# A change to a kernel

A Trainium2 kernel in raw Bass. Each change is traced through the code before it is run; then its result is given, and at the end why.

## The inputs

From the reference program:

~~~python
D_MODEL = 1024
BATCH = 1
SEQ = 512
DEPTH = 2
N_A = DEPTH // 2
N_B = DEPTH - N_A
RET_HEADS = 4
RET_QK_DIM = D_MODEL // RET_HEADS
RET_V_DIM = 2 * RET_QK_DIM
RET_V_TOTAL = RET_HEADS * RET_V_DIM
RET_CHUNK = 128
A_IN_WIDTH = 2 * D_MODEL + 2 * RET_V_TOTAL
SWA_HEAD_DIM = 64
SWA_Q_HEADS = D_MODEL // SWA_HEAD_DIM
SWA_KV_HEADS = SWA_Q_HEADS // 8
SWA_GROUP = SWA_Q_HEADS // SWA_KV_HEADS
SWA_Q_WIDTH = SWA_Q_HEADS * SWA_HEAD_DIM
KV_WIDTH = SWA_KV_HEADS * SWA_HEAD_DIM
WINDOW = 128
BLOCK = 128
REL_BUCKETS = 32
REL_MAX_DIST = 128
EPS = 1e-6
DEPTH_2 = 1
D_MIX = D_MODEL
MLA_HEADS = 4
MLA_NOPE = 128
MLA_ROPE = 64
MLA_QK = MLA_NOPE + MLA_ROPE
MLA_V = 128
MLA_Q_LORA = 384
MLA_KV_LORA = 256
DIFF_HEADS = 4
DIFF_DQK = 64
DIFF_DV = 2 * DIFF_DQK
IN_MLA = MLA_Q_LORA + MLA_KV_LORA + MLA_ROPE
IN_DIFF_Q = DIFF_HEADS * 2 * DIFF_DQK
IN_DIFF_V = DIFF_HEADS * DIFF_DV
IN_COLS = IN_MLA + 2 * IN_DIFF_Q + IN_DIFF_V
ROPE_THETA = 10000.0
Q_BLOCK = 128
RMS_EPS = 1e-6
def setup_inputs(seed=0):
    out = dict(first_inputs(seed))
    for name, value in second_inputs(seed + 1).items():
        if name != "x":
            out[name + "_2"] = value
    return out
def setup_inputs(seed=0):
    import zlib
    import numpy as np
    out = dict(_drawn_inputs(seed))
    spreads = {}
    factors = {'kv_norm_g': 8.0,
     'k_norm_g': 8.0,
     'b_norm_g': 8.0,
     'b_q_norm_g': 8.0,
     'b_sinks': 6.701,
     'ada_b_2': 4.533,
     'norm1_g_2': 8.0,
     'mla_q_lat_g_2': 22.472,
     'mla_w_q_up_2': 5.953,
     'mla_kv_lat_g_2': 24.598,
     'mla_w_kv_up_2': 3.583,
     'mla_q_g_2': 25.12,
     'mla_k_g_2': 8.0,
     'diff_q_g_2': 64.0,
     'diff_k_g_2': 64.0,
     'diff_lq1_2': 64.0,
     'diff_lk1_2': 64.0,
     'diff_lq2_2': 200.0,
     'diff_lk2_2': 8.0,
     'diff_subln_g_2': 200.0,
     'norm2_g_2': 8.0,
     'peer_w_q_2': 3.006,
     'peer_sub_keys_2': 3.026,
     'peer_u_2': 3.343,
     'peer_v_2': 3.0}
    for name, (base, spread) in spreads.items():
        noise = np.random.default_rng([zlib.crc32(name.encode()), seed]).standard_normal(out[name].shape)
        drawn = base * np.exp(spread * noise) if base else spread * noise
        out[name] = __import__('jax').numpy.asarray(drawn.astype(out[name].dtype))
    for name, factor in factors.items():
        out[name] = (out[name] * factor).astype(out[name].dtype)
    return out
~~~

## The kernel

This version passes the check below. Parts that the changes do not touch are left out, as marked.

~~~python
from collections import namedtuple
from contextlib import ExitStack
import numpy as np
import concourse.bass as bass
from concourse import mybir
F32 = mybir.dt.float32
U32 = mybir.dt.uint32
F32R = mybir.dt.float32r
F16 = mybir.dt.float16
ALU = mybir.AluOpType
ACT = mybir.ActivationFunctionType
AX = mybir.AxisListType
P = 128
T = 512
NT = T // P
D = 1024
KD = D // P
NB = 8
BANK = 512
RET_H = 4
RET_K = KD * 2
SWA_H, SWA_D, SWA_KV = 16, 64, 2
SWA_W = 2 * P
MLA_H, NOPE, ROPE = 4, 128, 64
Q_LAT, KV_LAT = 384, 256
DIFF_H = 4
HALF = ROPE // 2
PEER_H, NKEYS, TOPK = 8, 128, 16
WHOLE = TOPK // 2
SUMS = WHOLE * TOPK + TOPK - WHOLE
SLOTS = PEER_H * TOPK
GATHERED = 2
DENSE = NT - GATHERED
DT = DENSE * P
PAIR = 2
STEPS = NKEYS // PAIR
REGIONS = 4
RKEYS = NKEYS // REGIONS
RSTEPS = STEPS // REGIONS
# ... lines 40 to 42 left out
GATE_SCALE = 2.0 ** 15
NE = DENSE
HEAD_STEPS = STEPS // PEER_H
BLOCK = SLOTS * 2 * GATHERED // STEPS
HEAD_SLOTS = GATHERED * TOPK
# ... lines 48 to 51 left out
LOWEST = -3.0e38
# ... lines 53 to 55 left out
PIECE = 1024
NPIECE = 4
NEXPERTS = 15
NRING = 8
# ... lines 60 to 70 left out
    ROWS[_name] = (_at, _n)
NROWS = sum(n for _, n in ROWS.values())
ADA_ORDER = [0, 1, 2, 3, 6, 7, 8, 9, 4, 5, 10, 11]
# ... lines 74 to 79 stand in the diff
class Jobs:
    def __init__(self):
# ... lines 82 to 92 stand in the diff
        return self.place[key]
def plan_jobs():
    jobs = Jobs()
# ... lines 96 to 113 left out
    for half in range(2):
# ... lines 115 to 140 left out
    for half in range(2):
# ... lines 142 to 183 left out
    for half in range(2):
        for t in range(NT):
            jobs.add("c_out", half, t)
# ... lines 187 to 204 stand in the diff
    units = []
    for n in range(2):
        units += [Unit(("b_in", n, t), "q", 0, 8, SWA_D) for t in range(NT)]
# ... lines 208 to 216 left out
def network(nc, ins, out):
    jobs, att_units = plan_jobs()
# ... lines 219 to 227 left out
    pieces = []
    def cut(name, src, width, kt, kind, last=None, count=None):
        n = src.shape[1] // (width * kt)
        return [Piece(name + (p,), src[:, p * kt * width:(p + 1) * kt * width], kt, kind,
                      last if kind == "plain" or p == n - 1 else None) for p in range(n)]
# ... lines 233 to 247 left out
    for n, src in enumerate([ins["c_in0"], ins["c_in1"]] + [ins["c_in2"][n] for n in range(3)]):
        pieces += cut(("c_in", n), src, C_CHUNKS[n], 2, "split", ("c_in", n, NT - 1))
    pieces += cut(("q_up", 0), ins["w_q_up"], 768, 1, "plain", ("q_rope", NT - 1))
    pieces += cut(("kv_up", 0), ins["w_kv_up"], 1024, 1, "plain", ("v_up", NT - 1))
# ... lines 252 to 258 stand in the diff
    c_ahead = {n: split_at["c_in", n, 3] + 1 + NPIECE for n in range(4)}
    counted = {piece.name: n + 1 for n, piece in enumerate([x for x in splits if x.last is None])}
    with ExitStack() as ctx:
        address = {}
        def sb(name, shape, dt=F32):
            address[name] = (nc.sbuf_base + 31) // 32 * 32
            return ctx.enter_context(nc.sbuf_tensor(name, shape, dt))
        def sem(name):
            return ctx.enter_context(nc.semaphore(name))
        xres = sb("xres", [P, NT, D])
        ring = sb("ring", [P, 3 * NPIECE * PIECE])
        hT = sb("hT", [P, KD, T])
        work = sb("work", [P, 24576])
# ... lines 272 to 277 left out
        iota = sb("iota", [P, NKEYS])
        consts = sb("consts", [P, NROWS + 2 * NT * HALF + P + 8 * 16])
        rows = consts[:, 0:NROWS]
        ident = sb("ident", [P, P])
# ... lines 282 to 287 left out
        modcol = sb("modcol", [P, 6, KD])
# ... lines 289 to 291 left out
        ps = ctx.enter_context(nc.psum_tensor("ps", [P, NB, BANK], F32))
        def parts(name, of, at, *dims):
            n = int(np.prod(dims))
            v = nc.alloc_sbuf_tensor_at(name, [P, n], F32R, offset=address[of] + 4 * at)
            return v[:].rearrange("p (a b) -> p a b", b=dims[-1]) if len(dims) == 2 else v[:]
        def W(at, *dims):
            n = int(np.prod(dims))
            v = work[:, at:at + n]
            if len(dims) == 2:
                v = v.rearrange("p (a b) -> p a b", b=dims[1])
            elif len(dims) == 3:
                v = v.rearrange("p (a b c) -> p a b c", b=dims[1], c=dims[2])
            elif len(dims) == 4:
                v = v.rearrange("p (a b c d) -> p a b c d", b=dims[1], c=dims[2], d=dims[3])
            return v
# ... lines 307 to 309 left out
        def row(name):
            at, n = ROWS[name]
            return rows[:, at:at + n]
# ... lines 313 to 319 stand in the diff
                "c_out": parts("o_hi_c", "work", 4096, KD, T)}
        o_lo = {"a_out": parts("o_lo_a", "work", 8192, RET_K, T), "b_out": parts("o_lo_b", "work", 8192, KD, T),
                "c_out": parts("o_lo_c", "work", 10240, KD, T)}
# ... lines 323 to 345 left out
        c_qnT, c_qrT, c_knT = W(1024, MLA_H, T), W(3072, 2, T), W(14336, MLA_H, T)
        c_qrr = [W(7680, 256), W(7936, 256), W(24064, 256), W(24320, 256)]
        c_s = W(4096, 8, BANK)
# ... lines 349 to 355 stand in the diff
            v=W(11264, 2, NE, TOPK), idxf=W(11392 + b * 2 * EK, 2, NE, TOPK), idx=W(11584, 2, NE, TOPK).bitcast(U32),
            pos=W(11680, 3, EK).bitcast(U32), posf=W(11840 + b * 2 * EK, 2, EK),
            past=W(12032, EK)) for b in range(2)]
        eq_place = lambda v, at: v[:, at:at + EK * TOPK].rearrange("p (k a) -> p k a", a=TOPK)
        pick_eq = [[eq_place(work, 10240), eq_place(tables, 0)],
# ... lines 361 to 372 stand in the diff
        LateRanking = namedtuple("LateRanking", "rank eq sums sel")
        def late_places(place):
# ... lines 375 to 387 left out
        d_h2 = tables[:, 2048:4096].rearrange("p (t d) -> p t d", d=D)
        grid = W(0, RSTEPS, RSTEPS, PAIR * BATCH).rearrange("p x y (j t) -> p x y j t", t=BATCH)
        u_ring, v_ring = W(16384, 2, PAIR, KD, P), W(20480, 2, PAIR, D)
        twins = lambda v: v.bitcast(F16).rearrange("p (g n t) -> p g n t", g=BATCH // TWIN, t=TWIN)
        wide_iota = consts[:, 0:NKEYS * TWIN // 2].bitcast(F16).rearrange("p (i t) -> p i t", t=TWIN)
# ... lines 393 to 399 stand in the diff
        w_high = sem("w_high")
        w_split = sem("w_split")
# ... lines 402 to 409 stand in the diff
        const_loaded = sem("const_loaded")
        ret_loaded = sem("ret_loaded")
# ... lines 412 to 419 left out
        xn_done = sem("xn_done")
# ... lines 421 to 464 left out
        route_e = sem("route_e")
        routed = sem("routed")
        placed = sem("placed")
        pick_step = sem("pick_step")
        picked = sem("picked")
        keys_loaded = sem("keys_loaded")
        x_kept = sem("x_kept")
        x_back = sem("x_back")
        late_step = sem("late_step")
        late_placed = sem("late_placed")
        late_exp = sem("late_exp")
# ... lines 476 to 482 stand in the diff
        hot_ready = sem("hot_ready")
        spread_summed = sem("spread_summed")
        spread_kept = sem("spread_kept")
        u_done = sem("u_done")
# ... lines 487 to 489 left out
        g_loaded = [sem(f"g_loaded{r}") for r in range(NEXPERTS)]
# ... lines 491 to 498 left out
        def full(eng, *key):
            b, use = jobs(*key)
            eng.wait_ge(bank_full[b], use + 1)
            return ps[:, b, :]
        def taken(ins_, *key):
            ins_.then_inc(bank_free[jobs(*key)[0]], 1)
        def drained(eng, *key):
            b, use = jobs(*key)
            eng.wait_ge(bank_free[b], use + 1)
        def raw(*name):
            c = place[name]
            n = pieces[c].src.shape[1]
            at = c % NPIECE * PIECE
            return ring[:, at:at + n].rearrange("p (k c) -> p k c", k=pieces[c].kt)
        def arrived(eng, *name):
            c = place[name]
            eng.wait_ge(piece_loaded[c % NPIECE], 16 * (c // NPIECE + 1))
        def high_low(*name):
            q = split_at[name]
            n = splits[q].src.shape[1]
            return [v[q % NPIECE][:, 0:n].rearrange("p (k c) -> p k c", k=splits[q].kt) for v in (w_hi, w_lo)]
# ... lines 520 to 528 left out
        def _(sp):
            for t in range(NT):
                sp.dma_start(xres[:, t, :], ins["x"][t * P:(t + 1) * P, :]).then_inc(x_loaded[t], 16)
                if t == 0:
                    sp.dma_start(ident[:], ins["ident"]).then_inc(const_loaded, 16)
                    sp.dma_start(cols[:], ins["cols"]).then_inc(const_loaded, 16)
            for c, piece in enumerate(pieces):
                name = piece.name
                if name == ("a_in", 1, 0):
                    sp.dma_start(trigA, ins["trig_a"]).then_inc(ret_loaded, 16)
                    sp.dma_start(decay, ins["decay"]).then_inc(ret_loaded, 16)
                if c >= NPIECE:
                    before = pieces[c - NPIECE]
                    if before.kind == "ada":
                        sp.wait_ge(ada_step, KD * before.name[1] + 2 * before.name[2] + 2)
                    elif before.kind == "split":
                        sp.wait_ge(w_split, split_at[before.name] + 1)
# ... lines 546 to 548 left out
                sp.dma_start(ring[:, at:at + piece.src.shape[1]], piece.src).then_inc(piece_loaded[c % NPIECE], 16)
                if name == ("pq", 0, 0):
                    full(sp, "mT", KD - 1)
                    sp.dma_start(keys[:], ins["sub_keys"].rearrange("p (a n) -> p a n", n=NKEYS)).then_inc(keys_loaded, 16)
                if name == ("a_out", 1, 0):
                    drained(sp, "ret_s", RET_H - 1, NT - 1)
                    sp.dma_start(gates, ins["gate_b"]).then_inc(gate_bias, 16)
# ... lines 556 to 562 stand in the diff
                sp.dma_start(u_ring[:, b, :, :, :].rearrange("p j k i -> p (j k i)").unsqueeze(1),
                             u_rows[:, bass.ds(n, 1), :]).then_inc(u_loaded[b], 16)
            def load_v(n, b):
# ... lines 566 to 571 stand in the diff
                load_v(n, n)
            for n in range(2):
                sp.wait_ge(u_done, n + 1)
                load_u(n + 2, n)
            with sp.Fori(1, STEPS // 2 - 1) as turn:
                for b in range(2):
                    n = turn * 2 + b
                    sp.wait_ge(v_done, n - 1)
                    load_v(n, b)
                    sp.wait_ge(u_done, n + 1)
                    load_u(n + 2, b)
            for n in range(STEPS - 2, STEPS):
                sp.wait_ge(v_done, n - 1)
                load_v(n, n % 2)
            for t in range(NT):
                sp.wait_ge(out_ready, t + 1)
                sp.dma_start(out[t * P:(t + 1) * P, :], xres[:, t, :]).then_inc(stored, 16)
            sp.wait_ge(x_kept, 16 * NT)
            sp.wait_ge(stored, 16 * NT)
            sp.wait_ge(row_loaded, 16 * 7)
            sp.wait_ge(gate_bias, 16)
        @block.tensor
        def _(pe):
            opened = [0]
            def start(*key):
                assert jobs.number[key] == opened[0], key
                opened[0] += 1
                b, use = jobs(*key)
                if use:
                    pe.wait_ge(bank_free[b], use)
                return ps[:, b, :]
            def end(mm, *key):
                mm.then_inc(bank_full[jobs(*key)[0]], 1)
# ... lines 605 to 877 left out
            for k in range(KD):
                src = c_om if k < 4 else c_od
                transposes(("mT", k), lambda t: src[t][:, (k % 4) * P:(k % 4 + 1) * P],
# ... lines 881 to 928 stand in the diff
                for t in range(BATCH):
                    for part in range(PARTS):
# ... lines 931 to 943 stand in the diff
                for j in range(PAIR):
                    for t in range(DENSE):
                        for half in range(2):
                            mm = pe.matmul(ps[:, 2 * t + half, :],
                                           tmp[:, s, j * DT + t * P:j * DT + (t + 1) * P],
# ... lines 949 to 973 stand in the diff
                dense_u(n, 32)
            for q in range(REGIONS):
# ... lines 976 to 985 left out
        def _(dve):
            def stream_norm(n, xn, t):
                dve.wait_ge(rr_done, NT * n + t + 1)
                dve.tensor_scalar(xn[:, t, :], xres[:, t, :], stat[:, 2, t:t + 1], None, ALU.mult).then_inc(xn_done, 1)
# ... lines 990 to 1029 left out
            def ada_out(n):
                part, half = ADA_ORDER[n] // 2, ADA_ORDER[n] % 2
# ... lines 1032 to 1050 left out
            taken(dve.tensor_scalar(bias_mask, bias_mask, float(SWA_D ** 0.5), None, ALU.mult), "bias", 0)
# ... lines 1052 to 1335 left out
            def att_scores(n):
# ... lines 1337 to 1339 left out
                for c in range(1 if kind == "m" else 2):
# ... lines 1341 to 1345 left out
                    taken(dve.tensor_tensor_reduce(
                        out=c_s[:, sl, 0:N], in0=o[:, 0:N], in1=mask,
                        scale=float((NOPE + ROPE) ** -0.5 if kind == "m" else ROPE ** -0.5), scalar=LOWEST,
# ... lines 1349 to 1406 left out
            for k in range(KD):
# ... lines 1408 to 1412 left out
                else:
                    taken(dve.scalar_tensor_tensor(lo, o, lam[:, 6:7], hi, ALU.mult, ALU.subtract), "mT", k)
# ... lines 1415 to 1430 stand in the diff
                def __call__(self, ins_):
                    ins_.then_inc(self.semaphore, 1)
                    self.done += 1
                def settle(self):
                    dve.wait_ge(self.semaphore, self.done)
# ... lines 1436 to 1450 left out
            def rank_keys(step, r, n, src):
                both = [(p, t) for p in range(2) for t in range(n)]
                top16(step, src, [r.scr[:, a, :] for a in range(2 * n)], [r.v[:, p, t, :] for p, t in both],
                      [r.idx[:, p, t, :] for p, t in both])
                step(dve.tensor_copy(r.idxf[:], r.idx[:]))
                wide = [P, n, WHOLE, TOPK]
                step(dve.tensor_tensor(r.cand[:, :, 0:WHOLE * TOPK].rearrange("p t (a b) -> p t a b", b=TOPK),
                                       r.v[:, 0, :, 0:WHOLE].unsqueeze(3).to_broadcast(wide),
                                       r.v[:, 1].unsqueeze(2).to_broadcast(wide), ALU.add))
                step(dve.tensor_tensor(r.cand[:, :, WHOLE * TOPK:SUMS], r.v[:, 0, :, WHOLE:TOPK],
                                       r.v[:, 1, :, 0:1].to_broadcast([P, n, TOPK - WHOLE]), ALU.add))
                step.settle()
# ... lines 1463 to 1479 left out
            def one_hot_place(step, r, n, a, eq):
                step(dve.tensor_tensor(eq, r.posf[:, a, :].unsqueeze(2).to_broadcast([P, n * TOPK, TOPK]),
                                       iota[:, 0:TOPK].unsqueeze(1).to_broadcast([P, n * TOPK, TOPK]), ALU.is_equal))
# ... lines 1483 to 1489 left out
            def late_piece(h, piece):
# ... lines 1491 to 1548 left out
                else:
# ... lines 1550 to 1555 left out
                    dve.sem_inc(late_placed, 1)
            for h in range(PEER_H):
                r = early[h % 2]
                for p in range(2):
# ... lines 1560 to 1575 stand in the diff
            step.settle()
            step(dve.tensor_tensor(g_all, g_all, r_sum[:, 0, :].unsqueeze(2).to_broadcast(by_head), ALU.subtract))
            step.settle()
# ... lines 1579 to 1585 stand in the diff
            step(dve.reciprocal(r_sum[:, 1, :], r_sum[:, 0, :]))
            step.settle()
# ... lines 1588 to 1597 stand in the diff
            o = full(dve, "pairs", 2)
            split = Steps(gate_part)
# ... lines 1600 to 1603 left out
            taken(dve.tensor_copy(gT[1], g_rest), "pairs", 2)
            for i in range(3):
                drained(dve, "pairs", i)
            step.settle()
            dve.wait_ge(iota_ready, 1)
            def one_hots(region, m):
# ... lines 1610 to 1615 left out
                dve.tensor_tensor(hot_j[s][1], of(jT, RKEYS), numbers(region * RKEYS, RKEYS),
                                  ALU.is_equal).then_inc(hot_step, 1)
                dve.tensor_tensor(hot_i[s], of(iT, NKEYS), numbers(0, NKEYS), ALU.is_equal)
                dve.wait_ge(hot_step, m + 1)
                for part in range(PARTS):
                    last = dve.tensor_tensor(hot_j[s][part], hot_j[s][1], of(gT[part], RKEYS), ALU.mult)
# ... lines 1622 to 1627 stand in the diff
                    u, k = block * BLOCK // TOPK, block * BLOCK % TOPK + r
                    n = (h * HEAD_STEPS + block) * BLOCK + r
                    e = n % NEXPERTS
                    dve.wait_ge(g_loaded[e], 16 * (n // NEXPERTS + 1))
                    dve.tensor_tensor_reduce(out=experts[e], in0=experts[e], in1=d_h2[:, u, :],
                                             scale=1.0, scalar=0.0, op0=ALU.mult, op1=ALU.add,
                                             accum_out=r_a[:, h, u, k:k + 1]).then_inc(g_used, 1)
            def head_coefs(h):
                dve.wait_ge(late_exp, GATHERED * (h + 1))
# ... lines 1637 to 1643 left out
            def gather_v(h, block):
                for r in range(BLOCK):
# ... lines 1646 to 1648 left out
                    dve.wait_ge(g_loaded[e], 16 * (n // NEXPERTS + 1))
                    dve.wait_ge(g_used, n + 1 - GATHERED)
# ... lines 1651 to 1698 left out
        def _(act):
# ... lines 1700 to 1707 left out
            def high_parts(end):
                while split_n[0] < min(end, len(splits)):
                    q = split_n[0]
                    piece = splits[q]
                    if q >= NPIECE:
                        used(act, splits[q - NPIECE])
                    arrived(act, *piece.name)
                    n = piece.src.shape[1]
                    at = place[piece.name] % NPIECE * PIECE
                    act.activation(w_hi[q % NPIECE][:, 0:n], ring[:, at:at + n], ACT.Copy).then_inc(w_high, 1)
                    split_n[0] += 1
# ... lines 1719 to 1796 left out
            for n in range(NT + 1):
                if n >= 1:
                    q = n - 1
                    for i in range(1, 8, 2):
# ... lines 1801 to 1803 left out
                        src = o.rearrange("p (m c) -> p m c", m=2)
# ... lines 1805 to 1822 left out
            for k in range(KD):
                o = full(act, "xT_c", k)
                act.activation(x_hi[:, k, :], o, ACT.Identity, scale=modcol[:, 1, k:k + 1],
                               bias=modcol[:, 0, k:k + 1]).then_inc(x_high, 1)
# ... lines 1827 to 1882 left out
            for k in range(KD):
                o = full(act, "mT", k)
                if k < 4:
# ... lines 1886 to 1929 stand in the diff
                act.wait_ge(spread_summed, m + 3)
                act.activation(dst, ps[:, 6 + s, :].rearrange("p (t n j) -> p n j t", n=RSTEPS, j=PAIR), ACT.Copy,
                               scale=1.0 / GATE_SCALE).then_inc(spread_kept, 1)
            def gelu(n):
                act.wait_ge(u_done, n + 1)
                if n >= 2:
# ... lines 1936 to 1945 stand in the diff
                    act.activation(g_late[:, h, u, :], g_late[:, h, u, :], ACT.Exp,
                                   accum_out=e_sum[:, h, u:u + 1]).then_inc(late_exp, 1)
            for n in range(STEPS):
# ... lines 1949 to 1962 left out
                if n == STEPS - HEAD_STEPS:
                    act.wait_ge(late_scored, PEER_H)
                    for t in range(NT):
                        act.dma_start(xres[:, t, :], ins["x_kept"][t * P:(t + 1) * P, :]).then_inc(x_back, 16)
        @block.gpsimd
        def _(pool):
# ... lines 1969 to 1992 left out
            def low_parts(end):
                while split_n[0] < min(end, len(splits)):
                    q = split_n[0]
                    piece = splits[q]
                    n = piece.src.shape[1]
                    at = place[piece.name] % NPIECE * PIECE
                    pool.wait_ge(w_high, q + 1)
                    pool.tensor_tensor(w_lo[q % NPIECE][:, 0:n], ring[:, at:at + n], w_hi[q % NPIECE][:, 0:n],
                                       ALU.subtract).then_inc(w_split, 1)
                    split_n[0] += 1
# ... lines 2003 to 2027 left out
            for u in range(DIFF_H * NT):
# ... lines 2029 to 2032 left out
                                   ALU.min, ALU.mult).then_inc(od_ms, 1)
                pool.wait_ge(od_ms, 2 * u + 1)
# ... lines 2035 to 2049 stand in the diff
                width = TOPK // 2
                while width:
                    steps_done += len(halves)
                    pool.wait_ge(pick_step, steps_done)
                    for a in halves:
                        if width > 1:
                            pool.tensor_tensor(eq[a][:, :, :, 0:width], eq[a][:, :, :, 0:width],
                                               eq[a][:, :, :, width:2 * width], ALU.add).then_inc(pick_step, 1)
                        else:
                            pool.tensor_tensor(r_sel[:, a, :, h, :], eq[a][:, :, :, 0], eq[a][:, :, :, 1],
                                               ALU.add).then_inc(picked, 1)
# ... lines 2061 to 2067 stand in the diff
                    for k in range(HEAD_SLOTS):
                        slot = (2 * h + phase) * HEAD_SLOTS + k
# ... lines 2070 to 2075 stand in the diff
                            experts[slot % NEXPERTS], None, table,
                            bass.IndirectOffsetOnAxis(ap=eidx[:, h, u, at:at + 1], axis=0)
                        ).then_inc(g_loaded[slot % NEXPERTS], 16)
# ... lines 2079 to 2084 left out
def shape_constants():
    f = np.float32
    c = {"ident": np.eye(P, dtype=f)}
    half = np.arange(P, dtype=f)
# ... lines 2089 to 2157 left out
def build(nc, arrays):
    ins = {n: nc.dram_tensor(f"in_{n}", v.shape, F32, kind="ExternalInput").ap() for n, v in arrays.items()}
    ins["x_kept"] = nc.dram_tensor("x_kept", [T, D], F32, kind="Internal").ap()
    ins["bias_rows"] = nc.dram_tensor("bias_rows", [P, SWA_H, 384], F32, kind="Internal").ap()
# ... lines 2162 to 2166 left out
    inputs = {n: np.asarray(v) for n, v in inputs.items()}
# ... lines 2168 to 2172 left out
~~~

## The check

Each version is built for the chip and then run in the instruction-level simulator with its race detector on. The run must end, and the outputs must be finite and agree with the reference within bounds. A version can fail by a data race, a semaphore race, a deadlock, NaN or inf, wrong values, a read of memory that it has not written, or a refusal by the build. The simulator fills memory that was never written with NaN and refuses most reads of bytes that still belong to an earlier tile.

## Change 1, to the kernel above

~~~diff
--- before.py
+++ after.py
@@ -74,6 +74,7 @@
 ADA_IN_A = 8
 ADA_LAG = 2
 ATT_LAG = 4
+LATE_FIRST = 10
 ATT_SLOTS = 8
 C_CHUNKS = {0: Q_LAT, 1: KV_LAT + ROPE, 2: BANK, 3: BANK, 4: BANK}
 Ranking = namedtuple("Ranking", "scr cand cscr eq v idxf idx pos posf past")
@@ -82,11 +83,12 @@
         self.number, self.place = {}, {}
         self.turn, self.uses = 0, [0] * NB
     def add(self, *key):
-        b = self.turn % NB
+        self.put(self.turn % NB, *key)
+        self.turn += 1
+    def put(self, b, *key):
         self.number[key] = len(self.number)
         self.place[key] = b, self.uses[b]
         self.uses[b] += 1
-        self.turn += 1
     def skip(self, banks):
         self.turn += banks
     def __call__(self, *key):
@@ -187,18 +189,22 @@
     for k in range(KD):
         jobs.add("xT_d", k)
     for f in range(2 * PEER_H + 1):
-        if f == 0:
-            jobs.add("pqT", 0)
-            jobs.add("pqT", 1)
-        elif 2 <= f < 2 * PEER_H:
+        if f < 2 * PEER_H:
             jobs.add("pqT", f)
         if f >= 1:
             jobs.add("peer_s", f - 1)
-        if f == 2 * PEER_H - 2:
-            for i in range(GATHERED * 2):
-                jobs.add("h2", i)
-    for i in range(3):
-        jobs.add("pairs", i)
+    for i in range(GATHERED * 2):
+        jobs.add("h2", i)
+    for f in range(LATE_FIRST):
+        jobs.add("pqL", f)
+        if f >= 1:
+            jobs.add("peer_l", f - 1)
+    for i, b in enumerate((4, 5, 1)):
+        jobs.put(b, "pairs", i)
+    for f in range(LATE_FIRST, 2 * PEER_H + 1):
+        if f < 2 * PEER_H:
+            jobs.put(f % 2, "pqL", f)
+        jobs.put(2 + f % 2, "peer_l", f - 1)
     return jobs, units
 Unit = namedtuple("Unit", "key what at heads width")
 def plan_headnorms():
@@ -252,7 +258,9 @@
     for n in range(2):
         pieces += cut(("c_out", n), ins["c_w_out"][n], BANK, 2, "split", ("c_out", n, NT - 1))
     for f in range(2 * PEER_H):
-        pieces += cut(("pq", f), ins["peer_w_q"][f], P, KD, "split", ("pqT", f))
+        pieces += cut(("pq", f), ins["peer_w_q"][f], P, KD, "plain", ("pqT", f))
+    for f in range(2 * PEER_H):
+        pieces += cut(("pql", f), ins["peer_w_q"][f], P, KD, "plain", ("pqL", f))
     place = {piece.name: c for c, piece in enumerate(pieces)}
     splits = [piece for piece in pieces if piece.kind == "split"]
     split_at = {piece.name: q for q, piece in enumerate(splits)}
@@ -313,7 +321,6 @@
         w_hi = [parts(f"w_hi{q}", "ring", (NPIECE + 2 * q) * PIECE, PIECE) for q in range(NPIECE)]
         w_lo = [parts(f"w_lo{q}", "ring", (NPIECE + 2 * q + 1) * PIECE, PIECE) for q in range(NPIECE)]
         x_hi = parts("x_hi", "hT", 0, KD, T)
-        d_hi, d_lo = parts("x_hi_d", "work", 0, KD, T), parts("x_lo_d", "work", 18432, KD, T)
         x_lo = {"a": parts("x_lo_a", "xres", 0, KD, T), "b": parts("x_lo_b", "work", 4096, KD, T),
                 "c": parts("x_lo_c", "work", 19968, KD, T)}
         o_hi = {"a_out": parts("o_hi_a", "work", 0, RET_K, T), "b_out": parts("o_hi_b", "work", 4096, KD, T),
@@ -349,7 +356,9 @@
         c_pT = hT[:, :, :]
         c_om = [W(8192 + t * 512, 512) for t in range(NT)]
         c_od = [W(0, 512), W(512, 512), tables[:, 2048:2560], tables[:, 2560:3072]]
-        d_xn, d_qT, d_s = W(0, NT, D), W(4096, 2, T), W(5120, 4, DENSE, NKEYS)
+        d_xn, d_qT = W(0, NT, D), W(23552, 4, DT)
+        d_s = [W(5120 + g * DT, DENSE, NKEYS) for g in range(PEER_H)] + \
+              [W(2048 + g * DT, DENSE, NKEYS) for g in range(PEER_H)]
         EK = NE * TOPK
         early = [Ranking(
             scr=W(7168, 2 * NE, NKEYS), cand=W(8192, NE, SUMS), cscr=W(9216, NE, SUMS), eq=None,
@@ -361,12 +370,14 @@
                    [eq_place(work, 22528), eq_place(work, 22528 + EK * TOPK)]]
         r_sel, r_g, r_sum = W(12288, 2, NE, PEER_H, TOPK), W(13312, NE, PEER_H, TOPK), W(13824, 2, NE * PEER_H)
         late_s = xres[:, :, :].rearrange("p t (f u n) -> p (t f) u n", u=GATHERED, n=NKEYS)
-        keys = W(16384, 2 * PEER_H, NKEYS)
+        keys = W(20480, 2 * PEER_H, NKEYS)
         kept = [hT[:, k, 0:GATHERED * P] for k in range(KD)]
-        iT, jT = kept[0][:, 0:P].bitcast(F16), kept[0][:, P:2 * P].bitcast(F16)
-        gT = [kept[1][:, 0:P].bitcast(F16), kept[1][:, P:2 * P].bitcast(F16)]
+        iT, jT = xres[:, 0, 0:P].bitcast(F16), xres[:, 0, P:2 * P].bitcast(F16)
+        gT = [xres[:, 0, 2 * P:3 * P].bitcast(F16), xres[:, 0, 3 * P:4 * P].bitcast(F16)]
         by_slot = lambda v: v[:, 0:GATHERED * SLOTS].rearrange("p (h u k) -> p h u k", u=GATHERED, k=TOPK)
-        eidx, g_late, r_a, r_coef = by_slot(kept[3].bitcast(U32)), by_slot(kept[4]), by_slot(kept[5]), by_slot(kept[6])
+        eidx = by_slot(consts[:, NKEYS:NKEYS + GATHERED * SLOTS].bitcast(U32))
+        g_late = by_slot(consts[:, NKEYS + GATHERED * SLOTS:NKEYS + 2 * GATHERED * SLOTS])
+        r_a, r_coef = by_slot(kept[5]), by_slot(kept[6])
         e_sum = kept[7][:, 0:GATHERED * PEER_H].rearrange("p (h u) -> p h u", u=GATHERED)
         e_inv = kept[7][:, 16:16 + GATHERED * PEER_H].rearrange("p (h u) -> p h u", u=GATHERED)
         r_y = [tables[:, 0:D], W(8192, D)]
@@ -393,7 +404,8 @@
         hot_i = [twins(ring[:, 8192 + b * 1024:8192 + (b + 1) * 1024]) for b in range(2)]
         hot_j = [[twins(v) for v in vs] for vs in ((ysum[:, 0:256], ysum[:, 256:512]), (spare[:, 0:256], spare[:, 256:512]))]
         g_rest = spare[:, 0:DT]
-        experts = [ring[:, r * D:(r + 1) * D] for r in range(NRING)] + [W(9216 + r * D, D) for r in range(NEXPERTS - NRING)]
+        experts = [ring[:, r * D:(r + 1) * D] for r in range(NPIECE, NRING)] + \
+                  [W(9216 + r * D, D) for r in range(NEXPERTS - NRING)] + [ring[:, r * D:(r + 1) * D] for r in range(NPIECE)]
         bank_full = [sem(f"bank_full{b}") for b in range(NB)]
         bank_free = [sem(f"bank_free{b}") for b in range(NB)]
         piece_loaded = [sem(f"piece_loaded{s}") for s in range(NPIECE)]
@@ -402,8 +414,6 @@
         w_used = sem("w_used")
         x_high = sem("x_high")
         o_high = sem("o_high")
-        d_high = sem("d_high")
-        d_made = sem("d_made")
         x_low = sem("x_low")
         x_again = sem("x_again")
         x_loaded = [sem(f"x_loaded{t}") for t in range(NT)]
@@ -476,7 +486,6 @@
         late_scored = sem("late_scored")
         iota_ready = sem("iota_ready")
         gate_part = sem("gate_part")
-        ranked = sem("ranked")
         u_loaded = [sem(f"u_loaded{b}") for b in range(2)]
         v_loaded = [sem(f"v_loaded{b}") for b in range(2)]
         hot_step = sem("hot_step")
@@ -556,7 +565,6 @@
                     full(sp, "a_in", 11, 3)
                     for t in range(NT):
                         sp.dma_start(xres[:, t, :], ins["x"][t * P:(t + 1) * P, :]).then_inc(x_again, 16)
-            full(sp, "peer_s", 2 * PEER_H - 1)
             u_rows = ins["u_steps"].rearrange("n p c -> p n c")
             v_rows = ins["peer_v"].rearrange("(i n) d -> i n d", i=NKEYS)
             def load_u(n, b):
@@ -566,6 +574,7 @@
                 sp.dma_start(v_ring[:, b, :, :], v_rows[:, bass.ds(n * PAIR, PAIR), :]).then_inc(v_loaded[b], 16)
             for n in range(2):
                 load_u(n, n)
+            full(sp, "peer_l", 2 * PEER_H - 1)
             sp.wait_ge(picked, 2 * PEER_H - 1)
             sp.wait_ge(routed, 2)
             for n in range(2):
@@ -881,48 +890,51 @@
                            lambda t: drained(pe, "att_o", att_of["m" if k < 4 else "d", k % 4, t]))
             output("c_out", "mT", 1, RET_K + KD)
             stream_transposes("xT_d", d_xn, 3)
-            def query(f, passes, first=False, last=False):
-                w_parts = high_low("pq", f, 0)
-                o = ps[:, jobs("pqT", f)[0], :]
-                for k in range(KD):
-                    for n, (w, v) in enumerate(passes):
-                        if f == 0:
-                            if v is d_hi:
-                                pe.wait_ge(d_high, k + 1)
-                            else:
-                                drained(pe, "xT_d", k)
-                        mm = pe.matmul(o, w_parts[w][:, k, :], v[:, k, :], start=first and k == 0 and n == 0,
-                                       stop=last and k == KD - 1 and n == len(passes) - 1)
-                if last:
-                    end(mm, "pqT", f)
-            for f in range(2):
-                start("pqT", f)
-                pe.wait_ge(w_split, split_at["pq", f, 0] + 1)
-                query(f, ((0, d_hi), (1, d_hi)), first=True)
+            def query(name, piece, f, tokens, ks):
+                w = raw(piece, f, 0)
+                if ks[0] == 0:
+                    start(name, f)
+                    arrived(pe, piece, f, 0)
+                o = ps[:, jobs(name, f)[0], 0:DT]
+                for k in ks:
+                    if name == "pqT" and f == 0:
+                        drained(pe, "xT_d", k)
+                    mm = pe.matmul(o, w[:, k, :], hT[:, k, tokens], start=(k == 0), stop=(k == KD - 1))
+                if ks[-1] == KD - 1:
+                    end(mm, name, f)
+            def key_scores(queries, name, g, buf):
+                drained(pe, queries, g)
+                o = start(name, g)
+                for t in range(DENSE):
+                    mm = pe.matmul(o[:, t * NKEYS:(t + 1) * NKEYS], d_qT[:, buf % 4, t * P:(t + 1) * P],
+                                   keys[:, g, :], start=True, stop=True)
+                end(mm, name, g)
+            ALL, EARLY, LATE = range(KD), slice(GATHERED * P, T), slice(0, GATHERED * P)
+            pe.wait_ge(keys_loaded, 16)
             for f in range(2 * PEER_H + 1):
-                if f < 2:
-                    query(f, ((0, d_lo),), last=True)
-                elif f < 2 * PEER_H:
-                    pe.wait_ge(w_split, split_at["pq", f, 0] + 1)
-                    start("pqT", f)
-                    query(f, ((0, d_hi), (1, d_hi), (0, d_lo)), first=True, last=True)
+                if f < 2 * PEER_H:
+                    query("pqT", "pq", f, EARLY, ALL)
                 if f >= 1:
-                    g = f - 1
-                    if g == 0:
-                        pe.wait_ge(keys_loaded, 16)
-                    drained(pe, "pqT", g)
-                    o = start("peer_s", g)
-                    for t in range(NT):
-                        mm = pe.matmul(o[:, t * NKEYS:(t + 1) * NKEYS], d_qT[:, g % 2, t * P:(t + 1) * P],
-                                       keys[:, g, :], start=True, stop=True)
-                    end(mm, "peer_s", g)
-                if f == 2 * PEER_H - 2:
-                    for i in range(GATHERED * 2):
-                        t, half = i // 2, i % 2
-                        o = start("h2", i)
-                        for k in range(4):
-                            mm = pe.transpose(o[:, k * P:(k + 1) * P], hT[:, half * 4 + k, t * P:(t + 1) * P], ident[:])
-                        end(mm, "h2", i)
+                    key_scores("pqT", "peer_s", f - 1, f - 1)
+            for i in range(GATHERED * 2):
+                t, half = i // 2, i % 2
+                o = start("h2", i)
+                for k in range(4):
+                    mm = pe.transpose(o[:, k * P:(k + 1) * P], hT[:, half * 4 + k, t * P:(t + 1) * P], ident[:])
+                end(mm, "h2", i)
+            for f in range(LATE_FIRST):
+                query("pqL", "pql", f, LATE, ALL)
+                if f >= 1:
+                    key_scores("pqL", "peer_l", f - 1, f - 1)
+            pe.wait_ge(picked, 2 * PEER_H - 1)
+            for i in range(3):
+                pe.wait_ge(routed, 3 if i == 2 else 2)
+                o = start("pairs", i)
+                src = r_sel[:, i, :, :, :] if i < 2 else r_g
+                for t in range(DENSE):
+                    mm = pe.transpose(o[:, t * P:(t + 1) * P],
+                                      src[:, t, :, :].rearrange("p h k -> p (h k)"), ident[:])
+                end(mm, "pairs", i)
             def spread_gates(m, s):
                 pe.wait_ge(hot_ready, m + 1)
                 pe.wait_ge(spread_kept, m + 1)
@@ -931,13 +943,14 @@
                         mm = pe.matmul(ps[:, 6 + s, t * RKEYS:(t + 1) * RKEYS], hot_i[s][:, t // TWIN, :, t % TWIN],
                                        hot_j[s][part][:, t // TWIN, :, t % TWIN], start=(part == 0), stop=(part == PARTS - 1))
                 mm.then_inc(spread_summed, 1)
-            def dense_u(s, load):
+            def dense_u(s, load, js=range(PAIR)):
                 pe.wait_ge(u_loaded[s], load)
-                for j in range(PAIR):
+                for j in js:
                     for k in range(KD):
                         mm = pe.matmul(ps[:, 4 + s, j * DT:(j + 1) * DT], u_ring[:, s, j, k, :],
                                        hT[:, k, GATHERED * P:T], start=(k == 0), stop=(k == KD - 1))
-                mm.then_inc(u_done, 1)
+                if js[-1] == PAIR - 1:
+                    mm.then_inc(u_done, 1)
             def dense_v(n, s, load, first=False, last=False):
                 pe.wait_ge(v_loaded[s], load)
                 pe.wait_ge(dense_coef, n + 1)
@@ -949,25 +962,23 @@
                                            v_ring[:, s, j, half * BANK:(half + 1) * BANK],
                                            start=first and j == 0, stop=last and j == PAIR - 1, skip_group_check=True)
                 mm.then_inc(v_done, 1)
-            for n, before in enumerate((("pqT", 2 * PEER_H - 1), ("peer_s", 2 * PEER_H - 2))):
-                assert jobs(*before)[0] == 4 + n
-                drained(pe, *before)
-                dense_u(n, 16)
-            pe.wait_ge(picked, 2 * PEER_H - 1)
-            for i in range(3):
-                pe.wait_ge(routed, 3 if i == 2 else 2)
-                o = start("pairs", i)
-                src = r_sel[:, i, :, :, :] if i < 2 else r_g
-                for t in range(DENSE):
-                    mm = pe.transpose(o[:, t * P:(t + 1) * P],
-                                      src[:, t, :, :].rearrange("p h k -> p (h k)"), ident[:])
-                end(mm, "pairs", i)
-            for b in range(NB):
+            for b in range(4, NB):
                 pe.wait_ge(bank_free[b], jobs.uses[b])
             pe.sem_inc(spread_summed, 2)
-            with pe.Fori(0, RSTEPS // 2) as turn:
-                for s in range(2):
-                    spread_gates(turn * 2 + s, s)
+            for m in range(RSTEPS):
+                spread_gates(m, m % 2)
+                f, half = LATE_FIRST + m // 2, m % 2
+                if f < 2 * PEER_H:
+                    query("pqL", "pql", f, LATE, ALL[half * 4:half * 4 + 4])
+                    if half == 1:
+                        key_scores("pqL", "peer_l", f - 1, f - 1)
+                else:
+                    if m == 2 * (2 * PEER_H - LATE_FIRST):
+                        key_scores("pqL", "peer_l", f - 1, f - 1)
+                    n, j = divmod(m - 2 * (2 * PEER_H - LATE_FIRST), PAIR)
+                    dense_u(n, 16, range(j, j + 1))
+            for b in range(4):
+                pe.wait_ge(bank_free[b], jobs.uses[b])
             for n in range(2):
                 spread_gates(n + RSTEPS, n)
                 dense_v(n, n, 16, first=n == 0)
@@ -1415,16 +1426,10 @@
             for n in range(4):
                 drained(dve, "ada", ADA_IN_A + n)
             add_residual("c_out", 3, d_xn, gates[:, 0, :])
-            for k in range(KD + 1):
-                if k < KD:
-                    o = full(dve, "xT_d", k)
-                    dve.wait_ge(d_high, k + 1)
-                    dve.tensor_scalar(hT[:, k, :], o, modcol[:, 4, k:k + 1], modcol[:, 3, k:k + 1],
-                                      ALU.mult, ALU.add).then_inc(d_made, 1)
-                if k >= 1:
-                    dve.wait_ge(d_made, k)
-                    taken(dve.tensor_tensor(d_lo[:, k - 1, :], hT[:, k - 1, :], d_hi[:, k - 1, :], ALU.subtract),
-                          "xT_d", k - 1)
+            for k in range(0, KD, 2):
+                o = full(dve, "xT_d", k)
+                taken(dve.tensor_scalar(hT[:, k, :], o, modcol[:, 4, k:k + 1], modcol[:, 3, k:k + 1],
+                                        ALU.mult, ALU.add), "xT_d", k)
             class Steps:
                 def __init__(self, semaphore):
                     self.semaphore, self.done = semaphore, 0
@@ -1560,16 +1565,13 @@
                     drained(dve, "peer_s", 2 * h + p)
                 if h >= 2:
                     dve.wait_ge(picked, 2 * (h - 1))
-                rank_keys(step, r, NE, [d_s[:, (2 * h + p) % 4, t, :] for p in range(2) for t in range(NE)])
-                dve.sem_inc(ranked, 1)
+                rank_keys(step, r, NE, [d_s[2 * h + p][:, t, :] for p in range(2) for t in range(NE)])
                 rank_pairs(step, r, NE, r_g[:, :, h, :])
-                for a in range(2):
-                    one_hot_place(step, r, NE, a, pick_eq[h % 2][a])
-                step.settle()
+                if h == PEER_H - 1:
+                    for a in range(2):
+                        one_hot_place(step, r, NE, a, pick_eq[h % 2][a])
+                    step.settle()
                 dve.sem_inc(placed, 1)
-                if 1 <= h <= 5:
-                    late_piece(0, h - 1)
-            full(dve, "pqT", 2 * PEER_H - 1)
             by_head = [P, NE * PEER_H, TOPK]
             g_all = r_g[:].rearrange("p t h k -> p (t h) k")
             step(dve.tensor_copy(r_sum[:, 0, :], g_all[:, :, 0]))
@@ -1579,7 +1581,10 @@
             dve.sem_inc(routed, 1)
             pick(step, r, NE, 1, pick_eq[h % 2][1], r_sel[:, 1, :, h, :])
             dve.sem_inc(routed, 1)
-            late_piece(0, 5)
+            for f in range(2):
+                drained(dve, "peer_l", f)
+            for piece in range(4):
+                late_piece(0, piece)
             dve.wait_ge(route_e, 1)
             step(dve.tensor_reduce(r_sum[:, 0, :], g_all, AX.X, ALU.add))
             step.settle()
@@ -1588,10 +1593,6 @@
             step(dve.tensor_tensor(g_all, g_all, r_sum[:, 1, :].unsqueeze(2).to_broadcast(by_head), ALU.mult))
             step.settle()
             dve.sem_inc(routed, 1)
-            late_piece(0, 6)
-            for i in range(GATHERED * 2):
-                drained(dve, "h2", i)
-            late_piece(0, 7)
             for i, dst in enumerate((iT, jT)):
                 o = full(dve, "pairs", i)
                 taken(dve.tensor_copy(dst, o[:, 0:DT]), "pairs", i)
@@ -1622,6 +1623,10 @@
                 last.then_inc(hot_ready, 1)
             for m in range(RSTEPS):
                 one_hots(0, m)
+                if 1 <= m <= 4:
+                    late_piece(0, 3 + m)
+            for i in range(GATHERED * 2):
+                drained(dve, "h2", i)
             coef_steps = Steps(coef_step)
             def gather_u(h, block):
                 for r in range(BLOCK):
@@ -1886,44 +1891,46 @@
                     act.activation(o_hi["c_out"][:, k, :], o, ACT.Copy).then_inc(o_high, 1)
                 else:
                     act.activation(o_hi["c_out"][:, k, :], o, ACT.Copy, scale=lam[:, 6:7]).then_inc(o_high, 1)
-            high_parts(split_at["pq", 0, 0] + 2)
+            high_parts(len(splits))
             stream_squares(3, d_xn, from_out("c_out"))
             for t in range(NT):
                 act.dma_start(ins["x_kept"][t * P:(t + 1) * P, :], xres[:, t, :]).then_inc(x_kept, 16)
-            for k in range(KD):
+            for k in range(1, KD, 2):
                 o = full(act, "xT_d", k)
-                act.activation(d_hi[:, k, :], o, ACT.Identity, scale=modcol[:, 4, k:k + 1],
-                               bias=modcol[:, 3, k:k + 1]).then_inc(d_high, 1)
+                taken(act.activation(hT[:, k, :], o, ACT.Identity, scale=modcol[:, 4, k:k + 1],
+                                     bias=modcol[:, 3, k:k + 1]), "xT_d", k)
+            def normalise_gates():
+                act.wait_ge(routed, 1)
+                g_flat = r_g[:].rearrange("p t h k -> p (t h k)")
+                act.activation(g_flat, g_flat, ACT.Exp).then_inc(route_e, 1)
+            def keep_query(name, scores, f):
+                o = full(act, name, f)
+                if f >= 4:
+                    full(act, scores, f - 4)
+                taken(act.activation(d_qT[:, f % 4, :], o[:, 0:DT], ACT.Copy), name, f)
+            def keep_late(g):
+                o = full(act, "peer_l", g)
+                taken(act.activation(late_s[:, g, :, :].rearrange("p t n -> p (t n)"), o[:, 0:DT], ACT.Copy), "peer_l", g)
             for f in range(2 * PEER_H + 1):
                 if f < 2 * PEER_H:
-                    high_parts(split_at["pq", f, 0] + NPIECE)
-                    o = full(act, "pqT", f)
-                    if f >= 2:
-                        full(act, "peer_s", f - 2)
-                    taken(act.activation(d_qT[:, f % 2, :], o, ACT.Copy), "pqT", f)
+                    keep_query("pqT", "peer_s", f)
                 if f >= 1:
-                    g = f - 1
-                    o = full(act, "peer_s", g)
-                    if g == 0:
-                        act.wait_ge(x_kept, 16 * NT)
-                        act.wait_ge(xn_done, NT * 4)
-                    if g >= 4:
-                        act.wait_ge(ranked, g // 2 - 1)
-                    act.activation(late_s[:, g, :, :].rearrange("p t n -> p (t n)"), o[:, 0:GATHERED * P], ACT.Copy)
-                    taken(act.activation(d_s[:, g % 4, :, :].rearrange("p t n -> p (t n)"), o[:, GATHERED * P:T],
-                                         ACT.Copy), "peer_s", g)
-                if f == 2 * PEER_H - 2:
-                    for i in range(GATHERED * 2):
-                        o = full(act, "h2", i)
-                        taken(act.activation(d_h2[:, i // 2, (i % 2) * BANK:(i % 2 + 1) * BANK], o, ACT.Copy), "h2", i)
-            for b in range(2):
-                drained(act, "peer_s", 2 * PEER_H - 1 - b)
-            full(act, "pqT", 2 * PEER_H - 1)
+                    o = full(act, "peer_s", f - 1)
+                    taken(act.activation(d_s[f - 1][:].rearrange("p t n -> p (t n)"), o[:, 0:DT], ACT.Copy),
+                          "peer_s", f - 1)
             act.activation(wide_iota, iota[:].unsqueeze(2).to_broadcast([P, NKEYS, TWIN]), ACT.Copy)\
                .then_inc(iota_ready, 1)
-            act.wait_ge(routed, 1)
-            g_flat = r_g[:].rearrange("p t h k -> p (t h k)")
-            act.activation(g_flat, g_flat, ACT.Exp).then_inc(route_e, 1)
+            for i in range(GATHERED * 2):
+                o = full(act, "h2", i)
+                taken(act.activation(d_h2[:, i // 2, (i % 2) * BANK:(i % 2 + 1) * BANK], o, ACT.Copy), "h2", i)
+            act.wait_ge(x_kept, 16 * NT)
+            act.wait_ge(xn_done, NT * 4)
+            for f in range(LATE_FIRST):
+                if f == LATE_FIRST - 2:
+                    normalise_gates()
+                keep_query("pqL", "peer_l", f)
+                if f >= 1:
+                    keep_late(f - 1)
             def keep_gates(region, m):
                 s, b = m % 2, m % RSTEPS
                 dst = grid[:, :, b] if region % 2 == 0 else grid[:, b]
@@ -1936,10 +1943,16 @@
                     act.wait_ge(v_done, n - 1)
                 act.activation(tmp[:, n % 2, :], ps[:, 4 + n % 2, :], ACT.Gelu).then_inc(dense_gelu, 1)
             act.sem_inc(spread_kept, 2)
+            for m in range(RSTEPS):
+                keep_gates(0, m)
+                f = LATE_FIRST + m // 2
+                if m % 2 == 1 and f < 2 * PEER_H:
+                    keep_query("pqL", "peer_l", f)
+                    keep_late(f - 1)
+                if m == 2 * (2 * PEER_H - LATE_FIRST):
+                    keep_late(f - 1)
             for n in range(2):
                 gelu(n)
-            for m in range(RSTEPS):
-                keep_gates(0, m)
             def late_exps(h):
                 act.wait_ge(late_placed, h + 1)
                 for u in range(GATHERED):
@@ -2035,15 +2048,21 @@
                 pool.tensor_scalar(rstat[:, 1, u:u + 1], rstat[:, 1, u:u + 1], EPS, None, ALU.add).then_inc(od_ms, 1)
                 pool.wait_ge(od_ms, 2 * u + 2)
                 pool.tensor_tensor(rstat[:, 2, u:u + 1], rstat[:, 1, u:u + 1], minus_half[:, 0:1], ALU.pow).then_inc(od_r, 1)
-            low_parts(split_at["pq", 0, 0] + 2)
+            low_parts(len(splits))
             stream_rsqrt(3)
-            low_parts(split_at["pq", 0, 0] + 6)
             steps_done = 0
             for h in range(PEER_H):
                 halves = range(2) if h + 1 < PEER_H else range(1)
                 eq = [v.rearrange("p (t k) a -> p t k a", k=TOPK) for v in pick_eq[h % 2]]
                 pool.wait_ge(placed, h + 1)
-                low_parts(split_at["pq", 2 * h, 0] + 8)
+                if h + 1 < PEER_H:
+                    steps_done += len(halves)
+                    for a in halves:
+                        place_of = early[h % 2].posf[:, a, :].unsqueeze(2).to_broadcast([P, EK, TOPK])
+                        pool.tensor_tensor(pick_eq[h % 2][a], place_of,
+                                           iota[:, 0:TOPK].unsqueeze(1).to_broadcast([P, EK, TOPK]),
+                                           ALU.is_equal).then_inc(pick_step, 1)
+                    pool.wait_ge(pick_step, steps_done)
                 for a in halves:
                     numbers = early[h % 2].idxf[:, a].unsqueeze(2).to_broadcast([P, NE, TOPK, TOPK])
                     pool.tensor_tensor(eq[a], eq[a], numbers, ALU.mult).then_inc(pick_step, 1)
@@ -2061,7 +2080,6 @@
                     width //= 2
             for u in range(GATHERED):
                 pool.memset(r_y[u], 0.0).then_inc(y_zero, 1)
-            full(pool, "pqT", 2 * PEER_H - 1)
             for h in range(PEER_H):
                 pool.wait_ge(late_placed, h + 1)
                 for phase, table in enumerate((ins["peer_u"], ins["peer_v"])):
@@ -2070,6 +2088,8 @@
                         u, at = (k // TOPK, k % TOPK) if phase == 0 else (k % GATHERED, k // GATHERED)
                         if 0 < slot < NEXPERTS:
                             pool.wait_ge(hot_ready, slot)
+                        if slot == NEXPERTS - NPIECE:
+                            full(pool, "pqL", 2 * PEER_H - 1)
                         if slot >= NEXPERTS:
                             pool.wait_ge(g_used, slot - NEXPERTS + 1)
                         pool.indirect_dma_start(
~~~

### Trace

1. Hunks in order.
 - `LATE_FIRST = 10`; `Jobs.put` with an explicit bank.
 - Plan: pqT/peer_s, h2, pqL 0..9 with peer_l 0..8, pairs in banks 4, 5, 1, then pqL in 0/1 and peer_l in 2/3.
 - Pieces: pq becomes plain and pql is added, reloading the same weights.
 - Buffers: d_hi/d_lo go; d_qT has 4 slots at work 23552; 16 d_s buffers; keys move to 20480; iT, jT, gT move to xres; eidx, g_late move to consts; expert order rotates.
 - Semaphores d_high, d_made, ranked go.
 - SP: `load_u` before the scores wait.
 - PE: query/key_scores, pairs earlier, unrolled spread loop with late queries inside.
 - DVE: alternate xT_d, no `ranked`, late pieces moved.
 - ACT: odd xT_d, keep_query/keep_late.
 - Pool: builds the one-hots for h<7; new wait at slot 11.

2. Banks. The removed assertion put old pqT 15 (offset s+33) in bank 4, so s ≡ 3. New pqT 0 is bank 3 and pqT f is s+2f-1. The h2 jobs are s+32..35, banks 3,4,5,6. pqL 0 is s+36, bank 7; pqL 1..9 are 0,2,4,6,0,2,4,6,0; peer_l 0..8 are 1,3,5,7,1,3,5,7,1. Then pqL 10..15 alternate 0,1 and peer_l 9..15 run 2,3,2,3,2,3,2.

3. Does `assert jobs.number[key] == opened[0]` hold? PE opens pqT f before peer_s f-1, then h2, then pqL f before peer_l f-1 to f=9, then pairs 0..2. In the m loop half 0 opens pqL 10+m//2, half 1 opens peer_l f-1; m=12 opens peer_l 15. That is the plan's order. It closes.

4. Reuse of banks. Pairs 2 needs bank 1 freed after peer_l 8, which ACT does at f=9. pqL 11 in bank 1 needs pairs 2 freed by DVE, before its one-hots. dense_u banks 4, 5 and spread banks 6, 7 are guarded by `for b in range(4, NB): pe.wait_ge(bank_free[b], jobs.uses[b])`: the last users are pairs 0, pairs 1, pqL 8 and peer_l 7. Banks 0..3 are guarded before `dense_v`. The Trainium skill's PSUM page makes any two engines in one bank and quadrant a collision; these waits keep them apart.

5. Cycle around pairs? ACT at f=8 stops on `act.wait_ge(routed, 1)`. PE at f=9 needs pqL 8 drained, so waits with it. DVE reaches routed 1 from peer_s and Pool's `picked` only. DVE then waits peer_l 0 and 1, kept by ACT at f=1 and 2, before its stop. `route_e` follows and gives routed 3. No cycle.

6. The spread loop. m=0: PE needs hot_ready 1 and spread_kept 1 (seeded 2), then half of pqL 10. m=1: the other half, then peer_l 9, needing pqL 9 drained at ACT f=9. ACT at m=1 keeps pqL 10 and peer_l 9. m=11: pqL 15, peer_l 14. m=12: peer_l 15 needs ACT's m=11 copy; ACT's `if m == 2 * (2 * PEER_H - LATE_FIRST)` is 12 with f-1=15. m=12..15 run dense_u halves (0,0),(0,1),(1,0),(1,1), with u_done at 13 and 15. The second `start` clears bits in the bank, but the first half has already finished accumulating. The u loads come after pql 15, whose slot is pql 11's; the release wait for a plain piece is in left-out lines, and pqL 11 precedes m=12 in any case.

7. d_qT slots. `if f >= 4: full(act, scores, f - 4)` makes the score matmul finish before overwrite. For pqL 0..3, ACT has already consumed peer_s 15. Closed.

8. Work layout. d_s takes 5120..7168 and 2048..4096; scr starts 7168. pick_eq[1] is 22528..23552, d_qT 23552..24576 (the end of work), keys 20480..22528. d_s over d_xn (0..4096) is written after peer_s 8, long after the xT_d transposes. keys is loaded after `full(sp, "mT", KD - 1)`; x_lo_c (19968..24064) belonged to c_in, done by then. Other tenants are left out. v_ring covers keys, pick_eq and d_qT, and `full(sp, "peer_l", 15)`, `picked` and `routed` precede load_v. u_ring (16384..20480) no longer meets keys.

9. Who still reads hT's late columns? pqL reads `hT[:, k, LATE]` to m=11, so kept[] must not be written sooner. iT, jT, gT, eidx, g_late moved away. r_a (kept[5]) is first written in gather_u, after `one_hots(0, 15)`; with two hot buffers that needs spread 13 complete, later on PE than pqL 15. The reuse wait itself is among left-out lines. The skill's TensorE page says matmuls complete in program order. e_sum (kept[7]) follows ACT's own wait for pqL 15.

10. iT/jT cover late_s 0 and gT covers late_s 1. Are those scores finished? `drained(dve, "peer_l", f)` for 0 and 1, then late pieces 0..3, then the copies. Four top-16 inputs exist (2 p × 2 t); the piece bodies are left out. Settles between stand in the printed lines. x_back rewrites xres at n=56; spread_gates stops at step 47 (gate 63), so iT's last read precedes it.

11. Later heads: DVE waits only for peer_l 0 and 1 explicitly. For h=1, late_s 2 and 3 are needed. ACT keeps them at f=3 and f=4, before any keep_gates; DVE's later one-hots wait through spread_summed, which needs spread_kept. keep_late 15 follows keep_gates 12 and precedes keep_gates 13, needed for spread 15, far before head 7. Ordered.

12. eidx and g_late take consts 128..640. wide_iota takes consts 0..64·TWIN; TWIN is left out, and 2 makes it end at 128. Consts is NROWS+512 wide. The rows were used in earlier phases; exact row places are left out. Nothing printed reads them afterwards.

13. Pool one-hots. posf of buffer h%2 is rewritten at h+2 only after `picked` ≥ 2(h+1), which includes head h. pick_eq reuse has the same chain through placed. posf must be settled at the end of rank_pairs, as the retained h=7 one_hot_place reads it directly; the end of rank_pairs is left out. Steps: one-hot 1, mult 1, adds 3 per half; waits add 1 plus 4. Balanced; h=7 skips the first on both sides. Operands are SBUF, legal for Pool.

14. Expert slots. Experts 0..3 are ring 4096..8192, 4..10 are work 9216..16384, 11..14 are ring 0..4096, the piece slots. The first write there is slot 11, after `full(pool, "pqL", 15)`. Slots 4..10 overwrite r_sel and r_g, after pairs are drained, because late_placed follows. Pool waiting for pqL 15 blocks no one-hot, so no cycle.

15. xT_d: DVE takes even k, ACT odd k, each freeing its own bank; pqT 0 waits for every k. Operands are plain fp32 on both sides, so the removed F32R split loses no accuracy. The early d_h2 reads wait on `drained(dve, "h2", i)` before gather_u.

16. Weighing. No printed line gives a failure. The riskiest new access is iT/jT/gT over late_s 0 and 1, closed by late pieces 0..3 preceding the copies; the late ranking buffers during the grid writes and the consts extent rest on left-out lines. The forecast is a pass.

Verdict before the run: it passes the check (chance of passing: 75 in 100).

### Result

The version was refused by the build.

~~~text
AssertionError: tensor_tensor on nc.gpsimd: is_equal with in0 dt.float32, in1 dt.float32 and out dt.float32 has no Pool-engine datapath: with a floating-point out the Pool engine runs only pow, or add, subtract and mult on floating-point inputs (neuron-cc: NCC_IBIR766 "the Pool engine only supports pow/add/subtract/mult for float TensorTensor", or NCC_IXCG966 / NCC_IXCG083 when in0 is a 32- or 64-bit integer); use nc.vector.tensor_tensor
  line 2190, in kernel: build(nc, arrays)
  line 2183, in build: network(nc, ins, out)
  line 1980, in network: @block.gpsimd
  line 2062, in _: pool.tensor_tensor(pick_eq[h % 2][a], place_of,
~~~

## Trying a fix

The build stops at line 2062, `pool.tensor_tensor(pick_eq[h % 2][a], place_of,` with `ALU.is_equal`: in0, in1 and out are all dt.float32, and with a floating-point out the Pool engine's tensor_tensor runs only pow, or add, subtract and mult on floating-point inputs. The change set this off when it took `one_hot_place` from DVE for heads 0 to 6 and gave the comparison to Pool. Step 13 of the trace weighed operand memory and counts but not the operation. A repair can compare on DVE, settle before `placed`, and drop Pool's two extra `pick_step` increments with their wait. Restoring the DVE lines is the direct place, since the message itself names `nc.vector.tensor_tensor`. Pool's remaining printed tensor_tensor calls in this loop use mult and add.

~~~diff
--- before.py
+++ after.py
@@ -1568,8 +1568,7 @@
                 rank_keys(step, r, NE, [d_s[2 * h + p][:, t, :] for p in range(2) for t in range(NE)])
                 rank_pairs(step, r, NE, r_g[:, :, h, :])
-                if h == PEER_H - 1:
-                    for a in range(2):
-                        one_hot_place(step, r, NE, a, pick_eq[h % 2][a])
-                    step.settle()
+                for a in range(2):
+                    one_hot_place(step, r, NE, a, pick_eq[h % 2][a])
+                step.settle()
                 dve.sem_inc(placed, 1)
             by_head = [P, NE * PEER_H, TOPK]
@@ -2056,12 +2055,4 @@
                 eq = [v.rearrange("p (t k) a -> p t k a", k=TOPK) for v in pick_eq[h % 2]]
                 pool.wait_ge(placed, h + 1)
-                if h + 1 < PEER_H:
-                    steps_done += len(halves)
-                    for a in halves:
-                        place_of = early[h % 2].posf[:, a, :].unsqueeze(2).to_broadcast([P, EK, TOPK])
-                        pool.tensor_tensor(pick_eq[h % 2][a], place_of,
-                                           iota[:, 0:TOPK].unsqueeze(1).to_broadcast([P, EK, TOPK]),
-                                           ALU.is_equal).then_inc(pick_step, 1)
-                    pool.wait_ge(pick_step, steps_done)
                 for a in halves:
                     numbers = early[h % 2].idxf[:, a].unsqueeze(2).to_broadcast([P, NE, TOPK, TOPK])
~~~

DVE now writes both one-hots of every head and settles before `placed`; Pool starts with the multiply. Per half Pool counts one multiply and three adds, and `steps_done` again grows before each halving, so the waits balance. Reuse of `pick_eq` and `posf` at h+2 stays behind `picked` at 2(h-1). The refusal stopped the build early, so the moved late pieces, the `consts` tenants or the unrolled spread loop may still hide a fault. A pass is more likely than not. Chance of passing: 66 in 100.

The patched version passed the check.

The pass confirms the cause and shows the printed order holding in the simulator's run; the patched version was not run on a chip. The patch cures the fault for the check and gives up the move of the one-hots for heads 0 to 6 to Pool. The forecast's "at h+2 stays behind `picked` at 2(h-1)" is misindexed: at head h+2 the wait is for 2(h+1). The printed code shows no other place to mend.

## Why change 1 failed

The rule that decides comes from the message: what the Pool engine accepts in a `tensor_tensor` depends on the ALU operation together with the dtypes, and a comparison with a floating-point out is outside it. The message gives float32 for both inputs and the output of the refused call. The printed code agrees: `work` and `iota` come from `sb` with its default F32, and `place_of` is a view of `posf` without a bitcast. The declaration of `tables` is in left-out lines. Before the change these lines were protected because `dve` made the comparison for every head and Pool only multiplied and added.

On a chip. The build refuses this version, so no program exists and nothing reaches a chip.

The trace in hindsight. Step 13 is wrong in its last sentence: "Operands are SBUF, legal for Pool." It took the operation with these dtypes as permitted, and no line supported that.

The printed code held the warning. The Pool `tensor_tensor` calls printed around the new one use only `ALU.subtract`, `ALU.mult`, `ALU.add` and `ALU.pow`. The new call was the only printed one that brought a comparison to that engine, with an F32 out, so `is_equal` was the item to question. Those neighbours do not prove the refusal, but they mark the one unsupported assumption.

The count in step 13 does hold: five increments per half against waits of one plus four. Step 16 named the `iT`/`jT`/`gT` overlay as the riskiest access and so ranked the new instruction too low. Its sentence "No printed line gives a failure." is false too: the printed Pool call is the one that the build refused. The overlay and the bank order were first run in the patched version, which passed with both unchanged.

To carry over. When a change moves a `tensor_tensor` to the Pool engine, check its ALU operation together with the input and output dtypes, as well as the operands' memory. By the message, with a floating-point out only pow, or add, subtract and mult on floating-point inputs, are accepted there, so `is_equal` on float32 is refused.
